# A change to a kernel

A Trainium2 kernel in Tile for eight cores. Each change is traced through the code before it is run; then its result is given, and at the end why.

## The reference

~~~python
import jax, jax.numpy as jnp
from jax import lax
import numpy as np
D_MODEL = 2048
BATCH = 1
SEQ = 1024
DEPTH = 1
CHUNK = 64
MIX_WIDTH = D_MODEL
ATT_WIDTH = MIX_WIDTH // 2
HG_WIDTH = MIX_WIDTH - ATT_WIDTH
ATT_HEAD_DIM = 128
ATT_HEADS = ATT_WIDTH // ATT_HEAD_DIM
ATT_LEFT_CHUNKS = 8
ATT_BAND = ATT_LEFT_CHUNKS + 1
MAX_REL = 128
HG_EXPAND = 128
HG_HEADS = HG_WIDTH // HG_EXPAND
HG_KDIM = HG_EXPAND
HG_FDIM = HG_HEADS * HG_KDIM
HG_VDIM = HG_WIDTH // HG_HEADS
IN_SPLITS = (ATT_WIDTH, ATT_WIDTH, ATT_WIDTH, ATT_WIDTH, HG_FDIM, HG_FDIM, HG_WIDTH, HG_WIDTH)
IN_COLS = sum(IN_SPLITS)
EPS = 1e-6
kernel_name = "hymba_chunkattn_hgrn2_adaln_block"
def _rms(x, g):
    xf = x.astype(jnp.float32)
    y = xf * lax.rsqrt(jnp.mean(xf * xf, axis=-1, keepdims=True) + EPS)
    return (y * g.astype(jnp.float32)).astype(x.dtype)
def _chunk_attention(q, k, v, q_g, k_g, rel_bias):
    B, T, H, dh = q.shape
    N = T // CHUNK
    q = _rms(q, q_g).reshape(B, N, CHUNK, H, dh)
    k = _rms(k, k_g).reshape(B, N, CHUNK, H, dh)
    v = v.reshape(B, N, CHUNK, H, dh)
    pad = ((0, 0), (ATT_LEFT_CHUNKS, 0), (0, 0), (0, 0), (0, 0))
    kp = jnp.pad(k, pad)
    vp = jnp.pad(v, pad)
    band_idx = jnp.arange(N)[:, None] + jnp.arange(ATT_BAND)[None, :]
    kb = kp[:, band_idx].reshape(B, N, ATT_BAND * CHUNK, H, dh)
    vb = vp[:, band_idx].reshape(B, N, ATT_BAND * CHUNK, H, dh)
    scores = jnp.einsum('bnqhd,bnkhd->bnhqk', q, kb).astype(jnp.float32) * (dh ** -0.5)
    qi = jnp.arange(CHUNK)
    kj = jnp.arange(ATT_BAND * CHUNK)
    dist = ATT_LEFT_CHUNKS * CHUNK + qi[:, None] - kj[None, :]
    bias_idx = jnp.clip(dist, -MAX_REL, MAX_REL) + MAX_REL
    bias = rel_bias.astype(jnp.float32)[:, bias_idx]
    valid = (jnp.arange(N)[:, None] + kj[None, :] // CHUNK) >= ATT_LEFT_CHUNKS
    scores = jnp.where(valid[None, :, None, None, :], scores + bias[None, None], -jnp.inf)
    p = jax.nn.softmax(scores, axis=-1).astype(v.dtype)
    out = jnp.einsum('bnhqk,bnkhd->bnqhd', p, vb)
    return out.reshape(B, T, H * dh)
def _hgrn2(q_raw, f_raw, i, lb, o_g):
    B, T, _ = q_raw.shape
    N = T // CHUNK
    out_dtype = i.dtype
    f32 = jnp.float32
    q = jax.nn.silu(q_raw.astype(f32))
    fr = f_raw.astype(f32)
    lb = lb.astype(f32)
    logf = jnp.log(lb + (1.0 - lb) * jax.nn.sigmoid(fr))
    k = (1.0 - lb) * jax.nn.sigmoid(-fr)
    v = i.astype(f32)
    def to_chunks(a, d):
        return a.reshape(B, N, CHUNK, HG_HEADS, d).transpose(1, 0, 3, 2, 4)
    qc, kc, lc = to_chunks(q, HG_KDIM), to_chunks(k, HG_KDIM), to_chunks(logf, HG_KDIM)
    vc = to_chunks(v, HG_VDIM)
    tril = jnp.arange(CHUNK)[:, None] >= jnp.arange(CHUNK)[None, :]
    def step(S, xs):
        qn, kn, vn, ln = xs
        b = jnp.cumsum(ln, axis=2)
        b_last = b[:, :, -1]
        inter = jnp.einsum('bhcd,bhde->bhce', qn * jnp.exp(b), S)
        diff = b[:, :, :, None, :] - b[:, :, None, :, :]
        decay = jnp.exp(jnp.where(tril[None, None, :, :, None], diff, -jnp.inf))
        A = jnp.einsum('bhtd,bhtsd,bhsd->bhts', qn, decay, kn)
        intra = jnp.einsum('bhts,bhse->bhte', A, vn)
        k_dec = kn * jnp.exp(b_last[:, :, None, :] - b)
        S_new = jnp.exp(b_last)[..., None] * S + jnp.einsum('bhsd,bhse->bhde', k_dec, vn)
        return S_new, inter + intra
    S0 = jnp.zeros((B, HG_HEADS, HG_KDIM, HG_VDIM), f32)
    _, o = lax.scan(step, S0, (qc, kc, vc, lc))
    o = o.transpose(1, 0, 3, 2, 4).reshape(B, T, HG_HEADS, HG_VDIM)
    o = _rms(o, o_g)
    return o.reshape(B, T, HG_WIDTH).astype(out_dtype)
def setup_float32(seed: int = 0) -> dict:
    key = jax.random.key(0)
    ks = jax.random.split(key, 16)
    D = D_MODEL
    f32 = jnp.float32
    nrm = lambda k, s: jax.random.normal(k, s, f32)
    return {
        "x": nrm(ks[0], (BATCH, SEQ, D)),
        "c": nrm(ks[1], (BATCH, D)),
        "norm_g": 1.0 + 0.1 * nrm(ks[2], (DEPTH, D)),
        "w_ada": nrm(ks[3], (DEPTH, D, 3 * D)) * D ** -0.5,
        "b_ada": 0.01 * nrm(ks[4], (DEPTH, 3 * D)),
        "w_in": nrm(ks[5], (DEPTH, D, IN_COLS)) * D ** -0.5,
        "q_norm_g": 1.0 + 0.1 * nrm(ks[6], (DEPTH, ATT_HEAD_DIM)),
        "k_norm_g": 1.0 + 0.1 * nrm(ks[7], (DEPTH, ATT_HEAD_DIM)),
        "rel_bias": 0.5 * nrm(ks[8], (DEPTH, ATT_HEADS, 2 * MAX_REL + 1)),
        "lower_bounds": nrm(ks[9], (DEPTH + 1, HG_FDIM)),
        "hg_norm_g": 1.0 + 0.1 * nrm(ks[10], (DEPTH, HG_VDIM)),
        "w_out": nrm(ks[11], (DEPTH, MIX_WIDTH, D)) * MIX_WIDTH ** -0.5,
    }
def reference_float32(x, c, norm_g, w_ada, b_ada, w_in, q_norm_g, k_norm_g, rel_bias,
              lower_bounds, hg_norm_g, w_out):
    B, T, D = x.shape
    lbs = jnp.cumsum(jax.nn.softmax(lower_bounds.astype(jnp.float32), axis=0), axis=0)
    offsets = np.cumsum(IN_SPLITS)[:-1].tolist()
    c_act = jax.nn.silu(c)
    for l in range(DEPTH):
        mod = c_act @ w_ada[l] + b_ada[l]
        shift, scale, gate = jnp.split(mod, 3, axis=-1)
        h = _rms(x, norm_g[l]) * (1.0 + scale[:, None, :]) + shift[:, None, :]
        proj = h @ w_in[l]
        a_q, a_k, a_v, a_z, g_q, g_f, g_i, g_z = jnp.split(proj, offsets, axis=-1)
        hs = (B, T, ATT_HEADS, ATT_HEAD_DIM)
        att = _chunk_attention(a_q.reshape(hs), a_k.reshape(hs), a_v.reshape(hs),
                               q_norm_g[l], k_norm_g[l], rel_bias[l])
        att = att * jax.nn.silu(a_z)
        hg = _hgrn2(g_q, g_f, g_i, lbs[l], hg_norm_g[l]) * jax.nn.silu(g_z)
        y = jnp.concatenate([att, hg], axis=-1) @ w_out[l]
        x = x + gate[:, None, :] * y
    return x
_drawn_inputs = setup_float32
def setup_float32(seed=0):
    import zlib
    import numpy as np
    out = dict(_drawn_inputs(seed))
    spreads = {}
    factors = {'b_ada': 5.985, 'q_norm_g': 8.0, 'k_norm_g': 8.0, 'rel_bias': 3.522, 'lower_bounds': 2.916}
    for name, (base, spread) in spreads.items():
        noise = np.random.default_rng([zlib.crc32(name.encode()), seed]).standard_normal(out[name].shape)
        drawn = base * np.exp(spread * noise) if base else spread * noise
        out[name] = __import__('jax').numpy.asarray(drawn.astype(out[name].dtype))
    for name, factor in factors.items():
        out[name] = (out[name] * factor).astype(out[name].dtype)
    return out
def setup_inputs():
    return {k: jnp.asarray(v).astype(jnp.bfloat16) for k, v in setup_float32(0).items()}
def reference(**inputs):
    out = reference_float32(**{k: v.astype(jnp.float32) for k, v in inputs.items()})
    return jax.tree.map(lambda v: v.astype(jnp.bfloat16), out)
~~~

## The kernel

This version passes the check below.

~~~python
import numpy as np
from concourse import bass, mybir
from concourse.libnrt import PhysicalAddress, get_dma_mask_from_physical, logical_to_physical_core_id
AF = mybir.ActivationFunctionType
ALU = mybir.AluOpType
BF = mybir.dt.bfloat16
F32 = mybir.dt.float32
U8 = mybir.dt.uint8
ALLC = ("core_a", "core_b", "hbm")
EPS = 1e-6
NEG = -1.0e30
PIECES = (1, 1, 2, 2, 2, 2, 2, 2, 2)
SA = 12
KS = 14
HT = 512
WARM0, WARM1, WARM = 6, 8, 1
OUT_GROUPS = ((0, 2), (2, 1), (3, 1), (4, 1), (5, 1), (6, 1), (7, 1))
def input_shard_spec():
    return {"rel_bias": (None, ALLC, None), "lower_bounds": (None, ALLC), "w_ada": (None, ALLC, None), "c": (None, ALLC)}
def _level_masks():
    m = np.zeros((128, 5, 2 * HT // 4), np.uint8)
    s = np.arange(128)[:, None]
    for l in range(5):
        h = 1 << l
        t = np.array([c for c in range(128) if (c // h) % 2 == 1])[None, :]
        ok = (s // (2 * h) == t // (2 * h)) & ((s // h) % 2 == 0)
        m[:, l] = np.tile(ok.astype(np.uint8), (1, 4))
    return m.reshape(128, 5 * 256)
def kernel(tc, ins, outs):
    import ml_dtypes
    nc = tc.nc
    out = outs[0]
    x = ins["x"][0]
    w_in = ins["w_in"][0]
    w_ada = ins["w_ada"][0]
    w_out = ins["w_out"][0]
    groups = [list(range(8))]
    SYNC = mybir.DependencyInfo(mybir.DependencyClass.Sync, mybir.DependencyReason.DATA)
    mask_dram = nc.inline_tensor(_level_masks(), name="lvl_masks")
    ident_dram = nc.inline_tensor(np.eye(128).astype(ml_dtypes.bfloat16), name="ident_c")
    fscr = nc.dram_tensor("bias_scr", [768], BF, kind="Internal")
    ET = mybir.EngineType
    def dep(inst, on, kind=SYNC):
        tc.add_manual_dep(inst.ins, on.ins.name, kind, reason="load behind this instruction")
    def store(cc, g, dst, src, t0, n):
        flat = dst[:].rearrange("p r n c -> p r (n c)")
        for arm in tc.SwitchCoreId([ET.Pool, ET.SP], n=256):
            rank, node = arm.logical % 8, arm.node_id_4
            base = arm.logical - rank
            phys = [logical_to_physical_core_id(base + r, node) for r in range(8)]
            to = PhysicalAddress.from_phys(phys[0], node_id=node)
            masks = [get_dma_mask_from_physical(p, phys[0]) for p in phys]
            if rank:
                inc = masks[rank].bit_count()
                cc.remote_dma(flat[:, rank], src[:].rearrange("p n c -> p (n c)"), remote_sem=cc.sems[g], local_sem=cc.sems[-1], pid=to.pnc, routing_id=to.rid, dma_engine_mask=masks[rank])
                if g == len(OUT_GROUPS) - 1:
                    cc.wait_inc(cc.sems[-1], len(OUT_GROUPS) * inc, acquire_for_writing=[src[:]], block_collective=True)
            else:
                cc.wait_entry_barrier(synchronizes=[flat])
                cc.wait_inc(cc.sems[g], sum(m.bit_count() for m in masks[1:]), acquire=[flat])
                view = out[0].rearrange("(t p) (r c) -> p r t c", p=128, r=8)[:, :, t0:t0 + n, :]
                nc.sync.dma_start(out=view[:, 0], in_=src[:])
                for u in range(n):
                    nc.sync.dma_start(out=view[:, 1:8, u], in_=dst[:, 1:8, u])
    with (
        tc.sbuf_pool(name="const", bufs=1) as cp,
        tc.sbuf_pool(name="big", bufs=1) as bp,
        tc.psum_pool(name="pj", bufs=3, reuse_waits="tile") as pjp,
        tc.psum_pool(name="pw", bufs=3, reuse_waits="tile") as pwp,
        tc.psum_pool(name="psc", bufs=1, reuse_waits="tile") as psc,
    ):
        def pj(shape, dt=F32):
            return pjp.tile(shape, dt, name="pj", tag="pj")
        def pw(shape, dt=F32):
            return pwp.tile(shape, dt, name="pw", tag="pw")
        hpool = tc.sbuf_pool(name="hpool", bufs=1, side="right")
        hp = hpool.__enter__()
        spool = tc.sbuf_pool(name="start", bufs=1)
        sp = spool.__enter__()
        pid = nc.sync.partition_id()
        pidv = nc.vector.partition_id()
        modg = [bp.tile([128, 8, n], F32, name=f"modg{j}") for j, n in enumerate((16, SA, 16, 16 - SA))]
        hg = [hp.tile([128, 8, n, 128], BF, name=f"hg{i}") for i, n in enumerate(PIECES)]
        mixh = [bp.tile([128, 8, HT], BF, name=f"mixh{s}") for s in range(2)]
        mixa = [bp.tile([128, 8, HT], BF, name=f"mixa{s}") for s in range(2)]
        NP = len(PIECES)
        x_sb = sp.tile([128, 2048], BF, name="x_sb")
        xn = sp.tile([128, 16, 128], BF, name="xn")
        prm = sp.tile([2, 128], BF, name="prm")
        prmb = sp.tile([64, 128], BF, name="prmb")
        prm2 = cp.tile([5, 128], BF, name="prm2")
        ident = cp.tile([128, 128], BF, name="ident")
        rb = cp.tile([1, 257], BF, name="rb")
        wm = [sp.tile([128, 2, 2048], BF, name=f"wm{j}") for j in range(2)]
        ws = sp.tile([128, 3, KS, 128], BF, name="ws")
        w_sb = bp.tile([128, 6, 16, 128], BF, name="w_sb")
        w_vi = bp.tile([128, 16, 2, 128], BF, name="w_vi")
        masks = cp.tile([128, 5, 256], U8, name="masks")
        wg = bp.tile([128, 2, 2048], BF, name="wg")
        wo = bp.tile([128, 16, 256], BF, name="wo")
        xr = bp.tile([128, 8, 256], BF, name="xr")
        wav = w_ada.rearrange("(k p) (j c) -> p k j c", p=128, j=3)
        wiv = w_in.rearrange("(k p) (j r s) -> p k j r s", p=128, j=8, r=8)
        TS = {5: 0, 4: 1, 1: 2, 0: 3, 3: 4, 7: 5}
        PA = (5, 4, 1)
        KT = [(hg[i], u) for i, n in enumerate(PIECES) for u in range(n)]
        def load_w(j, k0, k1):
            ks = slice(k0, k1)
            dst = w_vi[:, ks, 0 if j == 2 else 1, :] if j in (2, 6) else w_sb[:, TS[j], ks, :]
            return nc.sync.dma_start(out=dst, in_=wiv[:, ks, j, bass.ds(pid, 1), :].rearrange("p k r s -> p k (r s)"))
        def rhs(k, s):
            t, u = KT[k]
            return t[:, 4 * s:4 * s + 4, u, :]
        def lhs(k, r):
            t, u = KT[k]
            return t[:, r, u, :]
        with tc.collective(
            replica_groups=groups,
            shared_outs=[t[:] for t in (*modg[:2], modg[3], *hg)],
            sems=3 + NP,
        ) as cc:
            sems = list(cc.sems)
            def gather(dst, src, pat, on=None):
                sem = sems.pop()
                inc = cc.remote_dma_broadcast_einops(dst, src, remote_sem=sem, repeat=pat)
                trig = cc.last_trigger
                if on is not None:
                    dep(trig, on)
                cc.wait_inc(sem, inc, acquire=[dst])
                return trig
            start = tc.manual_schedule(engines={ET.PE, ET.DVE, ET.Activation, ET.SP, ET.Pool})
            start.__enter__()
            nc.scalar.preload_act_table_set("natural_log_exp_and_others")
            nc.scalar.dma_start(out=prm[0:2, :], in_=ins["c"].rearrange("o (a p) -> (o a) p", p=128))
            nc.scalar.dma_start(out=wm[1][:, :, 0:256], in_=wav[:, :, 1, 0:256])
            nc.scalar.dma_start(out=ident[:], in_=ident_dram[:, :])
            nc.scalar.dma_start(out=prmb[0:48, :], in_=ins["b_ada"].rearrange("o (a p) -> (o a) p", p=128))
            nc.scalar.dma_start(out=prmb[48:64, :], in_=ins["norm_g"].rearrange("o (a p) -> (o a) p", p=128))
            for i in range(2):
                nc.sync.dma_start(out=x_sb[:, i * 1024:(i + 1) * 1024], in_=x[bass.ds(pid * 128, 128), i * 1024:(i + 1) * 1024])
            nc.sync.dma_start(out=wm[1][:, :, 256:768], in_=wav[:, :, 1, 256:768])
            nc.sync.dma_start(out=wm[1][:, :, 768:SA * 128], in_=wav[:, :, 1, 768:SA * 128])
            for j in PA:
                load_w(j, 0, 2)
            for j in PA[:2]:
                load_w(j, 2, 4)
            warm = sp.tile([128, HT], BF, name="warm")
            nc.vector.memset(warm[:], 0.0)
            ones = cp.tile([128, 128], BF, name="ones")
            nc.vector.memset(ones[:], 1.0)
            epst = cp.tile([128, 1], F32, name="epst")
            nc.vector.memset(epst[:], EPS)
            onef = cp.tile([128, 1], F32, name="onef")
            nc.vector.memset(onef[:], 1.0)
            mhalf = cp.tile([128, 1], F32, name="mhalf")
            nc.vector.memset(mhalf[:], -0.5)
            xt = [pw([128, 4, 128])[:] for _ in range(3)]
            xt.append(pj([128, 4, 128])[:])
            sct = psc.tile([128, 1024], F32, name="sc")
            misc = sct[:, 0:512]
            pprm = sct[:, 512:576].bitcast(BF)
            for i in range(WARM0):
                nc.tensor.matmul(xt[3].rearrange("p a t -> p (a t)"), lhsT=warm[:, 0:128], rhs=warm[:], start=True, stop=True)
            nc.tensor.transpose(pprm[:, 0:2], prm[0:2, :], ident[0:2, 0:2])
            prT = cp.tile([128, 66], F32, name="prT")
            nc.vector.tensor_copy(prT[:, 0:2], pprm[:, 0:2])
            for i in range(WARM1):
                nc.tensor.matmul(xt[3].rearrange("p a t -> p (a t)"), lhsT=warm[:, 0:128], rhs=warm[:], start=True, stop=True)
            def mod_gemv(w, pm, fs, first=True, last=True, o=0):
                for f in fs:
                    for k in range(2):
                        nc.tensor.matmul(pm[:, f - o:f - o + 1], lhsT=w[:, k, f * 128:(f + 1) * 128], rhs=cact[:, k:k + 1], start=(first and f == fs[0] and k == 0), stop=(last and f == fs[-1] and k == 1))
            def mod_send(pm, j, o, n=16):
                m = cp.tile([128, n], F32, name=f"msend{j}")
                return m, nc.vector.tensor_tensor(m[:], pm, b8[:, o:o + n], op=ALU.add)
            def mod_sum(j, m=None):
                if m is None:
                    m = cp.tile([128, 16], F32, name=f"mod{j}")[:]
                nc.vector.tensor_reduce(out=m, in_=modg[j][:].rearrange("p r f -> p f r"), axis=mybir.AxisListType.X, op=ALU.add)
                return m
            xsq = sp.tile([128, 2048], BF, name="xsq")
            ssx = cp.tile([128, 3], F32, name="ssx")
            thc = cp.tile([128, 2], F32, name="thc")
            nc.scalar.activation(thc[:], pprm[:, 0:2], AF.Exp, scale=-1.0)
            nc.scalar.activation(xsq[:, 0:1024], x_sb[:, 0:1024], AF.Square, scale=float(2048 ** -0.5), accum_out=ssx[:, 0:1])
            cact = cp.tile([128, 2], BF, name="cact")
            nc.vector.tensor_scalar(thc[:], thc[:], 1.0, None, op0=ALU.add)
            nc.vector.reciprocal(thc[:], thc[:])
            nc.vector.tensor_tensor(cact[:], thc[:], prT[:, 0:2], op=ALU.mult)
            nc.vector.tensor_tensor_reduce(out=xsq[:, 1024:1536], in0=x_sb[:, 1024:1536], in1=x_sb[:, 1024:1536], scale=1.0 / 2048, scalar=EPS, op0=ALU.mult, op1=ALU.add, accum_out=ssx[:, 1:2])
            nc.scalar.activation(xsq[:, 1536:2048], x_sb[:, 1536:2048], AF.Square, scale=float(2048 ** -0.5), accum_out=ssx[:, 2:3])
            ss01 = cp.tile([128, 1], F32, name="ss01")
            nc.vector.tensor_tensor(ss01[:], ssx[:, 0:1], ssx[:, 1:2], op=ALU.add)
            rsx = cp.tile([128, 1], F32, name="rsx")
            nc.scalar.activation(rsx[:], ssx[:, 2:3], AF.Ln, bias=ss01[:])
            nc.scalar.activation(rsx[:], rsx[:], AF.Exp, scale=-0.5)
            nc.scalar.preload_act_table_set("exp_and_others")
            dhi = cp.tile([128, 128], BF, name="dhi")
            dlo = cp.tile([128, 128], BF, name="dlo")
            b8 = cp.tile([128, 48], F32, name="b8")
            def start_params():
                nc.vector.tensor_copy(prT[:, 2:66], pprm[:, 2:66])
                nc.vector.tensor_scalar(b8[:, 16:32], prT[:, 18:34], 0.125, 0.125, op0=ALU.mult, op1=ALU.add)
            def start_diag():
                nc.vector.tensor_scalar(dhi[:], ident[:], rsx[:], None, op0=ALU.mult)
                nc.vector.scalar_tensor_tensor(dlo[:], ident[:], rsx[:], dhi[:], op0=ALU.mult, op1=ALU.subtract)
            def turn(*aa, part=(0, 1)):
                for i in part:
                    d = (dhi, dlo)[i]
                    for a in aa:
                        nc.tensor.matmul(xt[a % 4][:, a // 4, :], lhsT=x_sb[:, a * 128:(a + 1) * 128], rhs=d[:], start=(i == 0), stop=(i == 1))
            def evac(a, n=1):
                src = xt[a % 4][:, a // 4:a // 4 + n, :]
                dst = xn[:, a:a + 4 * n - 3:4, :]
                if a % 2 == 0:
                    nc.vector.tensor_copy(dst, src)
                else:
                    nc.scalar.copy(dst, src)
            pm1 = misc[:, 0:SA]
            mod_gemv(wm[1], pm1, range(0, 2), last=False)
            nc.tensor.transpose(pprm[:, 2:66], prmb[0:64, :], ident[0:64, 0:64])
            mod_gemv(wm[1], pm1, range(2, 6), first=False, last=False)
            start_params()
            start_diag()
            turn(0, 1, 2, 3)
            mod_gemv(wm[1], pm1, range(6, SA), first=False)
            evac(0)
            msend, msend_i = mod_send(pm1, 1, 16, SA)
            for a in range(1, 4):
                evac(a)
            piece0 = [sum(PIECES[:i]) for i in range(NP + 1)]
            def send_x(i, on=None):
                return gather(hg[i][:], xn[:, piece0[i]:piece0[i + 1], :], "R p a t -> S p R a t", on)
            send_x(0)
            gather(modg[1][:], msend[:], "R p f -> S p R f")
            send_x(1)
            send_x(2)
            frow = cp.tile([1, 768], BF, name="frow")
            brev = sp.tile([128, 640], BF, name="brev")
            bias = cp.tile([128, 640], BF, name="bias")
            for a in range(4, 16, 4):
                turn(*range(a, a + 4))
            for a in (5, 7):
                evac(a, 3)
            dep(load_w(PA[2], 2, 4), msend_i)
            for j in PA:
                load_w(j, 4, 6)
            nc.sync.dma_start(out=rb[:], in_=ins["rel_bias"].rearrange("o h n -> (o h) n"))
            nc.sync.dma_start(out=prm2[3:5, :], in_=ins["lower_bounds"][:, :])
            nc.sync.dma_start(out=prm2[0:1, :], in_=ins["q_norm_g"][:, :])
            nc.sync.dma_start(out=prm2[1:2, :], in_=ins["k_norm_g"][:, :])
            nc.sync.dma_start(out=prm2[2:3, :], in_=ins["hg_norm_g"][:, :])
            nc.scalar.activation(frow[:, 0:256], rb[:, 1:257], AF.Copy, scale=-1.0)
            nc.scalar.activation(frow[:, 256:768], rb[:, 256:257].to_broadcast([1, 512]), AF.Copy, scale=-1.0)
            for i in range(WARM):
                nc.tensor.matmul(sct[:, 512:1024], lhsT=warm[:, 0:128], rhs=warm[:], start=True, stop=True)
            sc_ = cp.tile([128, 16], F32, name="sc_")
            mod_sum(1, sc_[:, 0:SA])
            nc.vector.tensor_tensor(sc_[:, 0:SA], sc_[:, 0:SA], prT[:, 50:50 + SA], op=ALU.mult)
            def scale_w(k0, k1):
                for k in range(k0, k1):
                    nc.vector.tensor_scalar(ws[:, :, k, :], w_sb[:, 0:3, k, :], sc_[:, k:k + 1], None, op0=ALU.mult)
            scale_w(0, 2)
            for j in (0, 32):
                nc.vector.tensor_scalar(b8[:, j:j + 16], prT[:, 2 + j:18 + j], 0.125, None, op0=ALU.mult)
            for a in (4, 6):
                evac(a, 3)
            scale_w(2, 6)
            pf = [pj([128, HT]) for _ in range(2)]
            pq = [pj([128, HT]), pw([128, HT])]
            pk = [pw([128, HT]) for _ in range(2)]
            PAD = ((5, pf), (4, pq), (1, pk))
            bcol = cp.tile([128, 3], F32, name="bcol")
            bhalf = cp.tile([128, 2], F32, name="bhalf")
            def modulate(k):
                t, u = KT[k]
                v = t[:, :, u, :]
                if k not in (11, 13, 15):
                    nc.vector.tensor_scalar(v, v, sc_[:, k:k + 1], sh_[:, k:k + 1], op0=ALU.mult, op1=ALU.add)
                else:
                    nc.scalar.activation(v, v, AF.Identity, bias=sh_[:, k:k + 1], scale=sc_[:, k:k + 1])
            def mm_k(i, k):
                j, dst = PAD[i]
                w = ws[:, i, k, :] if k < KS else w_sb[:, i, k, :]
                return [nc.tensor.matmul(dst[s][:], lhsT=w, rhs=rhs(k, s), start=(k == 0), stop=(k == 15)) for s in range(2)]
            def after(insts, on):
                dep(insts[0], on)
            def head_params():
                pp2 = sct[:, 640:648].bitcast(BF)
                nc.tensor.transpose(pp2[:, 0:5], prm2[0:5, :], ident[0:5, 0:5])
                prT2 = cp.tile([128, 5], F32, name="prT2")
                nc.vector.tensor_copy(prT2[:], pp2[:, 0:5])
                qgf = cp.tile([128, 1], F32, name="qgf")
                nc.vector.tensor_scalar(qgf[:], prT2[:, 0:1], -float(128 ** -0.5), None, op0=ALU.mult)
                kgf = prT2[:, 1:2]
                ogf = cp.tile([128, 1], F32, name="ogf")
                nc.vector.tensor_scalar(ogf[:], prT2[:, 2:3], 0.5, None, op0=ALU.mult)
                lbt = cp.tile([128, 4], F32, name="lbt")
                nc.vector.tensor_tensor(lbt[:, 0:1], prT2[:, 3:4], prT2[:, 4:5], op=ALU.subtract)
                nc.scalar.activation(lbt[:, 0:1], lbt[:, 0:1], AF.Tanh, scale=0.5)
                nc.vector.tensor_scalar(lbt[:, 1:2], lbt[:, 0:1], -0.25, 0.25, op0=ALU.mult, op1=ALU.add)
                nc.vector.tensor_scalar(lbt[:, 2:3], lbt[:, 0:1], 0.25, 0.75, op0=ALU.mult, op1=ALU.add)
                nc.vector.tensor_scalar(lbt[:, 3:4], lbt[:, 1:2], 0.5, None, op0=ALU.mult)
                lbn = cp.tile([128, 1], F32, name="lbn")
                nc.vector.tensor_scalar(lbn[:], lbt[:, 1:2], -0.5, None, op0=ALU.mult)
                return qgf, kgf, ogf, lbt, lbn
            LATE = 14
            for k in range(LATE):
                M = mm_k(0, k)[0]
                for i in (1, 2):
                    mm_k(i, k)
                if k == 0:
                    send_x(3, M)
                    after([load_w(j, 6, 8) for j in PA], M)
                    nc.sync.dma_start(out=fscr[:].unsqueeze(0), in_=frow[:])
                    scale_w(6, 8)
                if k == 1:
                    send_x(4, M)
                    after([load_w(j, 8, 10) for j in PA], M)
                    scale_w(8, 10)
                if k == 2:
                    send_x(5, M)
                    dep(nc.sync.dma_start(out=wm[1][:, :, SA * 128:2048], in_=wav[:, :, 1, SA * 128:2048]), M)
                if k == 7:
                    pm3 = misc[:, 40:56 - SA]
                    mod_gemv(wm[1], pm3, range(SA, 16), o=SA)
                    msend3, _ = mod_send(pm3, 3, 16 + SA, 16 - SA)
                    gather(modg[3][:], msend3[:], "R p f -> S p R f")
                if k == 3:
                    send_x(6, M)
                    dep(nc.sync.dma_start(out=wm[0][:, :, 0:1024], in_=wav[:, :, 0, 0:1024]), M)
                    nc.sync.dma_start(out=wm[0][:, :, 1024:2048], in_=wav[:, :, 0, 1024:2048])
                    for j in PA:
                        load_w(j, 10, 12)
                if k == 4:
                    qgf, kgf, ogf, lbt, lbn = head_params()
                if k == 6:
                    after([load_w(j, 12, 14) for j in PA], M)
                if k == 8:
                    send_x(7, M)
                    scale_w(10, SA)
                    mod_sum(3, sc_[:, SA:16])
                    nc.vector.tensor_tensor(sc_[:, SA:16], sc_[:, SA:16], prT[:, 50 + SA:66], op=ALU.mult)
                    scale_w(SA, KS)
                if k == 9:
                    pm0 = misc[:, 16:32]
                    mod_gemv(wm[0], pm0, range(16))
                    msend0, msend0_i = mod_send(pm0, 0, 0)
                    gather(modg[0][:], msend0[:], "R p f -> S p R f")
                    after([load_w(j, 14, 16) for j in PA], M)
                    nc.sync.dma_start(out=brev[:], in_=bass.AP(fscr, 0, [[1, 128], [1, 640]]))
                if k == 10:
                    last_x = send_x(8, M)
                if k == 11:
                    for k0 in (0, 8):
                        for j in (2, 6):
                            ld = load_w(j, k0, k0 + 8)
                            if k0 == 0 and j == 2:
                                dep(ld, M)
                    nc.gpsimd.tensor_copy(bias[:], brev[:, ::-1])
                    nc.gpsimd.memset(bias[64:128, 0:64], -NEG)
                    nc.gpsimd.memset(bias[0:64, 576:640], -NEG)
                    sh_ = mod_sum(0)
                    shb = cp.tile([128, 16], BF, name="shb")
                    nc.vector.tensor_copy(shb[:], sh_)
                    for a in range(7):
                        modulate(a)
                if k == 12:
                    for i in range(3):
                        for a in range(KS):
                            nc.tensor.matmul(misc[:, 32 + i:33 + i], lhsT=w_sb[:, i, a, :], rhs=shb[:, a:a + 1], start=(i == 0 and a == 0), stop=(i == 2 and a == KS - 1))
                    nc.vector.tensor_copy(bcol[:], misc[:, 32:35])
                    nc.vector.tensor_scalar(bhalf[:], bcol[:, 0:2], 0.5, None, op0=ALU.mult)
                if k == 13:
                    for a in (14, 15, *range(7, 14)):
                        modulate(a)
            dep(nc.sync.dma_start(out=masks[:], in_=mask_dram[:, :].rearrange("p (l f) -> p l f", l=5)), M)
            for j in (0, 7, 3):
                for k0 in (0, 8):
                    load_w(j, k0, k0 + 8)
                if j == 0:
                    nc.sync.dma_start(out=wg[:], in_=wav[:, :, 2, :])
            nc.sync.dma_start(out=wo[:], in_=w_out.rearrange("(k p) (r c) -> p k r c", p=128, r=8)[:, :, bass.ds(pid, 1), :].rearrange("p k r c -> p k (r c)"))
            nc.sync.dma_start(out=xr[:], in_=x.rearrange("(tb p) (r c) -> p tb r c", p=128, r=8)[:, :, bass.ds(pid, 1), :].rearrange("p tb r c -> p tb (r c)"))
            for i in range(3):
                for k in range(LATE, 16):
                    mm_k(i, k)
            start.__exit__(None, None, None)
        with tc.collective(
            replica_groups=groups,
            shared_outs=[t[:] for t in (modg[2], *mixh, mixa[0])],
            sems=4,
        ) as cc:
            sems = list(cc.sems)
            order = tc.manual_schedule(engines={ET.PE})
            order.__enter__()
            spool.__exit__(None, None, None)
            wpool = tc.sbuf_pool(name="work", bufs=2, reuse_waits="tile")
            wp = wpool.__enter__()
            def g4(t, h):
                return t[:].rearrange("p (m w h) -> p m w h", w=2, h=h)
            H = []
            for s in range(2):
                t2 = wp.tile([128, HT], F32, name="t2", tag="t2")
                nc.scalar.activation(t2[:], pf[s][:], AF.Tanh, bias=bhalf[:, 0:1], scale=0.5)
                P = wp.tile([128, HT], F32, name="P")
                nc.vector.tensor_scalar(P[:], t2[:], lbt[:, 1:2], lbt[:, 2:3], op0=ALU.mult, op1=ALU.add)
                kk = wp.tile([128, HT], F32, name="kk")
                nc.vector.tensor_scalar(kk[:], t2[:], lbn[:], lbt[:, 3:4], op0=ALU.mult, op1=ALU.add)
                kb = wp.tile([128, HT], BF, name="kb")
                nc.scalar.copy(kb[:], kk[:])
                Sf = wp.tile([128, HT], F32, name="Sf", tag="Sf")
                nc.gpsimd.memset(Sf[:], 1.0)
                H.append(dict(P=P, kk=kk, kb=kb, Sf=Sf))
            for s in range(2):
                t1 = wp.tile([128, HT], F32, name="t1", tag="t1")
                gate_last = nc.scalar.activation(t1[:], pq[s][:], AF.Tanh, bias=bhalf[:, 1:2], scale=0.5)
                q = wp.tile([128, HT], F32, name="q")
                nc.vector.tensor_scalar(q[:], pq[s][:], bcol[:, 1:2], None, op0=ALU.add)
                nc.vector.scalar_tensor_tensor(q[:], t1[:], 1.0, q[:], op0=ALU.add, op1=ALU.mult)
                qb = wp.tile([128, HT], BF, name="qb")
                nc.scalar.copy(qb[:], q[:])
                H[s].update(q=q, qb=qb, At=wp.tile([128, 4, 128], BF, name="At"))
            kraw = [wp.tile([128, HT], F32, name="kraw", tag="att") for s in range(2)]
            for s in range(2):
                nc.scalar.activation(kraw[s][:], pk[s][:], AF.Identity, bias=bcol[:, 2:3])
            pool_last = []
            def diag(s):
                d = H[s]
                G = pw([128, 4, 128])
                for c in range(4):
                    nc.tensor.matmul(G[:, c, :], lhsT=d["kb"][:, c * 128:(c + 1) * 128], rhs=d["qb"][:, c * 128:(c + 1) * 128], start=True, stop=True)
                nc.vector.tensor_tensor(d["At"][:], G[:], ident[:].unsqueeze(1).to_broadcast([128, 4, 128]), op=ALU.mult)
            def level(s, l):
                d = H[s]
                q, P, kk, At, Sf = d["q"], d["P"], d["kk"], d["At"], d["Sf"]
                h = 1 << l
                m = HT // (2 * h)
                X = wp.tile([128, HT], BF, name="X", bufs=3)
                nc.gpsimd.tensor_tensor(g4(X, h)[:, :, 0, :], g4(kk, h)[:, :, 0, :], g4(Sf, h)[:, :, 0, :], op=ALU.mult)
                nc.vector.tensor_tensor(g4(X, h)[:, :, 1, :], g4(q, h)[:, :, 1, :], g4(P, h)[:, :, 1, :], op=ALU.mult)
                nc.gpsimd.tensor_tensor(g4(Sf, h)[:, :, 0, :], g4(Sf, h)[:, :, 0, :], g4(P, h)[:, :, 1, h - 1:h].to_broadcast([128, m, h]), op=ALU.mult)
                nc.vector.tensor_tensor(g4(P, h)[:, :, 1, :], g4(P, h)[:, :, 1, :], g4(P, h)[:, :, 0, h - 1:h].to_broadcast([128, m, h]), op=ALU.mult)
                G = pw([128, 4, 64])
                for c in range(4):
                    cs = slice(c * 64 // h, (c + 1) * 64 // h)
                    nc.tensor.matmul(G[:, c, :], lhsT=X[:, c * 128:(c + 1) * 128], rhs=g4(X, h)[:, cs, 1, :], start=True, stop=True)
                if l < 5:
                    nc.vector.copy_predicated(
                        At[:].rearrange("p c t -> p (c t)").rearrange("p (m w h) -> p m w h", w=2, h=h)[:, :, 1, :],
                        masks[:, l, :].rearrange("p (m h) -> p m h", h=h),
                        G[:].rearrange("p c t -> p (c t)").rearrange("p (m h) -> p m h", h=h))
                else:
                    for j in range(64 // h):
                        b0 = 2 * h * j
                        nc.scalar.copy(At[b0:b0 + h, :, b0 + h:b0 + 2 * h], G[b0:b0 + h, :, j * h:(j + 1) * h])
            def finish(s):
                d = H[s]
                d["qP"] = qP = wp.tile([128, HT], BF, name="qP")
                nc.vector.tensor_tensor(qP[:], d["q"][:], d["P"][:], op=ALU.mult)
                kS = wp.tile([128, HT], BF, name="kS")
                pool_last.append(nc.gpsimd.tensor_tensor(kS[:], d["kk"][:], d["Sf"][:], op=ALU.mult))
                pks = pw([128, 4, 128], BF)
                for c in range(4):
                    nc.tensor.transpose(pks[:, c, :], kS[:, c * 128:(c + 1) * 128], ident[:])
                d["kST"] = kST = wp.tile([128, 4, 128], BF, name="kST")
                nc.scalar.copy(kST[:], pks[:])
            vi = bp.tile([128, 8, 2, 128], BF, name="vi")
            def state(s):
                d = H[s]
                pd = pw([128, 4, 128])
                for c in range(4):
                    nc.tensor.matmul(pd[:, c, :], lhsT=d["kST"][:, c, :], rhs=vi[:, 4 * s + c, 1, :], start=True, stop=True)
                S = wp.tile([128, 4, 128], F32, name="S", tag="Sf")
                d["S"], d["Sb"] = S, wp.tile([128, 4, 128], BF, name="Sb")
                prev = H[0]["S"][:, 3, :] if s else None
                for c in range(4):
                    if prev is None:
                        nc.vector.tensor_copy(S[:, c, :], pd[:, c, :])
                    else:
                        nc.vector.scalar_tensor_tensor(S[:, c, :], prev, d["P"][:, c * 128 + 127:c * 128 + 128], pd[:, c, :], op0=ALU.mult, op1=ALU.add)
                    prev = S[:, c, :]
                nc.gpsimd.tensor_copy(d["Sb"][:], S[:])
            def sumsq(src):
                sq = wp.tile([128, HT], BF, name="sq")
                nc.scalar.activation(sq[:], src, AF.Square)
                return sq
            norm_last = []
            def rstd(sq):
                p = pw([128, HT])
                nc.tensor.matmul(p[:], lhsT=ones[:], rhs=sq[:], start=True, stop=True)
                r = wp.tile([128, HT], F32, name="r")
                nc.scalar.activation(r[:], p[:], AF.Ln, bias=epst[:], scale=1.0 / 128)
                norm_last.append(nc.scalar.activation(r[:], r[:], AF.Exp, scale=-0.5))
                return r
            def hg_out(s):
                d = H[s]
                po = pw([128, 4, 128])
                for c in range(4):
                    inter = d["Sb"][:, c - 1, :] if c else (H[0]["Sb"][:, 3, :] if s else None)
                    nc.tensor.matmul(po[:, c, :], lhsT=vi[:, 4 * s + c, 1, :], rhs=d["At"][:, c, :], start=True, stop=inter is None)
                    if inter is not None:
                        nc.tensor.matmul(po[:, c, :], lhsT=inter, rhs=d["qP"][:, c * 128:(c + 1) * 128], start=False, stop=True)
                d["po"] = po[:].rearrange("p c t -> p (c t)")
                d["sq"] = sumsq(d["po"])
            def hg_norm(s):
                d = H[s]
                r = rstd(d["sq"])
                d["on"] = on = wp.tile([128, HT], F32, name="on")
                nc.vector.scalar_tensor_tensor(on[:], d["po"], ogf[:], r[:], op0=ALU.mult, op1=ALU.mult)
            kT = bp.tile([128, 2, HT], BF, name="kT")
            qT = bp.tile([128, 2, HT], BF, name="qT")
            kTf = kT[:].rearrange("p s t -> p (s t)")
            att = []
            A = [dict() for _ in range(8)]
            def scores(i_):
                d, (s, c) = A[i_], divmod(i_, 4)
                j0 = max(0, i_ - 4)
                nk = i_ + 1 - j0
                W = nk * 128
                d["j0"], d["nk"] = j0, nk
                sc = psc.tile([128, 1024], F32, name="sc")
                lq = qT[:, s, c * 128:(c + 1) * 128]
                nc.tensor.matmul(sc[:, 0:min(W, 512)], lhsT=lq, rhs=kTf[:, j0 * 128:j0 * 128 + min(W, 512)], start=True, stop=True)
                if W > 512:
                    nc.tensor.matmul(sc[:, 512:W], lhsT=lq, rhs=kTf[:, j0 * 128 + 512:j0 * 128 + W], start=True, stop=True)
                sb = wp.tile([128, 640], F32, name="sb")
                mx = wp.tile([128, 1], F32, name="mx")
                nc.vector.tensor_tensor_reduce(out=sb[:, 0:W], in0=sc[:, 0:W], in1=bias[:, 640 - W:640], scale=1.0, scalar=3.0e38, op0=ALU.add, op1=ALU.min, accum_out=mx[:])
                d["Pm"] = Pm = wp.tile([128, 640], BF, name="Pm", tag="Pm", bufs=3)
                sm = wp.tile([128, 1], F32, name="sm")
                nc.scalar.activation(Pm[:, 0:W], sb[:, 0:W], AF.Exp, scale=-1.0, bias=mx[:], accum_out=sm[:])
                nc.vector.reciprocal(sm[:], sm[:])
                nc.vector.tensor_scalar(Pm[:, 0:W], Pm[:, 0:W], sm[:], None, op0=ALU.mult)
            def probsT(i_):
                d = A[i_]
                nk = d["nk"]
                pt = pw([128, 5, 128], BF)
                for j in range(nk):
                    nc.tensor.transpose(pt[:, j, :], d["Pm"][:, j * 128:(j + 1) * 128], ident[:])
                d["PT"] = PT = wp.tile([128, 5, 128], BF, name="PT")
                if i_ % 2:
                    nc.vector.tensor_copy(PT[:, 0:nk, :], pt[:, 0:nk, :])
                else:
                    nc.scalar.copy(PT[:, 0:nk, :], pt[:, 0:nk, :])
            def values(i_):
                d, (s, c) = A[i_], divmod(i_, 4)
                if c == 0:
                    att.append(wp.tile([128, 4, 128], F32, name="att", tag="att"))
                pa = pw([128, 128])
                for j in range(d["nk"]):
                    nc.tensor.matmul(pa[:], lhsT=vi[:, d["j0"] + j, 0, :], rhs=d["PT"][:, j, :], start=(j == 0), stop=(j == d["nk"] - 1))
                nc.scalar.copy(att[s][:, c, :], pa[:])
            plan = []
            def pump():
                for f in (plan.pop(0) if plan else ()):
                    f()
            def proj(j, s):
                p = pj([128, HT])
                for k in range(16):
                    nc.tensor.matmul(p[:], lhsT=w_sb[:, TS[j], k, :], rhs=rhs(k, s), start=(k == 0), stop=(k == 15))
                    if k % 4 == 3:
                        pump()
                return p
            def preload_ln():
                with tc.issue_after(gate_last.ins):
                    nc.scalar.preload_act_table_set("natural_log_exp_and_others")
            qk = {}
            def qk_sq(j, s, p):
                qk[j, s] = (p, sumsq(p[:]))
            def qk_norm(j, s):
                p, sq = qk[j, s]
                r = rstd(sq)
                dst, g = (kT, kgf) if j == 1 else (qT, qgf[:])
                nc.vector.scalar_tensor_tensor(dst[:, s, :], p[:], g, r[:], op0=ALU.mult, op1=ALU.mult)
            gd = wp.tile([128, 2, 2, 128], BF, name="gd", bufs=1)
            def send_gate():
                pg = pw([128, 16])
                mod_gemv(wg, pg, range(16))
                msend2, _ = mod_send(pg[:], 2, 32)
                gather(modg[2][:], msend2[:], "R p f -> S p R f")
            def make_gate():
                gsum = mod_sum(2)
                gcol = cp.tile([128, 2], F32, name="gcol")
                nc.vector.tensor_copy(gcol[:], gsum[:, bass.ds(pidv * 2, 2)])
                for i in range(2):
                    nc.vector.tensor_scalar(gd[:, 0, i, :], ident[:], gcol[:, i:i + 1], None, op0=ALU.mult)
                    nc.vector.scalar_tensor_tensor(gd[:, 1, i, :], ident[:], gcol[:, i:i + 1], gd[:, 0, i, :], op0=ALU.mult, op1=ALU.subtract)
            def use_gate():
                pg = pw([128, 256])
                for i in range(2):
                    nc.tensor.matmul(pg[:], lhsT=ones[:], rhs=gd[:, i, :, :].rearrange("p i c -> p (i c)"), start=(i == 0), stop=(i == 1))
                gate = cp.tile([128, 256], F32, name="gate")
                nc.scalar.copy(gate[:], pg[:])
                for k in (8, 12, 0, 4):
                    nc.gpsimd.tensor_tensor(wo[:, k:k + 4, :], wo[:, k:k + 4, :], gate[:].unsqueeze(1).to_broadcast([128, 4, 256]), op=ALU.mult)
            from functools import partial as F
            lv = [[F(level, s, l) for s in range(2)] for l in range(7)]
            plan = [[preload_ln, F(qk_sq, 1, 0, kraw[0]), F(qk_sq, 1, 1, kraw[1])], [F(diag, 0)], [F(diag, 1)] + lv[0], [F(qk_norm, 1, 0)] + lv[1], [F(qk_norm, 1, 1)] + lv[2], lv[3], lv[4], []]
            for tp in range(4):
                p = pj([128, 2, 256])
                for u in range(2):
                    for k in range(16):
                        nc.tensor.matmul(p[:, u, :], lhsT=lhs(k, 2 * tp + u), rhs=w_vi[:, k, :, :].rearrange("p j c -> p (j c)"), start=(k == 0), stop=(k == 15))
                    if u == 1:
                        nc.scalar.copy(vi[:, 2 * tp:2 * tp + 2, :, :].rearrange("p u j c -> p u (j c)"), p[:])
                    pump()
            Zp = {}
            def zact(j, s):
                p = Zp[j, s]
                t1 = wp.tile([128, HT], F32, name="t1", tag="t1")
                with tc.issue_after(norm_last[-1].ins):
                    nc.scalar.activation(t1[:], p[:], AF.Tanh, scale=0.5)
                z = wp.tile([128, HT], F32, name="t2", tag="t2")
                nc.vector.scalar_tensor_tensor(z[:], t1[:], 1.0, p[:], op0=ALU.add, op1=ALU.mult)
                Z[j, s] = z
            def mix_h(s):
                m = wp.tile([128, HT], BF, name="mh", tag="m")
                nc.vector.tensor_tensor(m[:], H[s]["on"][:], Z[7, s][:], op=ALU.mult)
                gather(mixh[s][:], m[:], "R p t -> S p R t")
            def mix_a(s):
                m = wp.tile([128, HT], BF, name="ma", tag="m")
                nc.vector.scalar_tensor_tensor(m[:], att[s][:].rearrange("p c t -> p (c t)"), 0.5, Z[3, s][:], op0=ALU.mult, op1=ALU.mult)
                gather(mixa[s][:], m[:], "R p t -> S p R t")
            Z = {}
            plan = [
                [send_gate, F(lv[5][0])], [F(lv[5][1])], [F(lv[6][0])], [F(lv[6][1])],
                [F(finish, 0)], [F(finish, 1), F(qk_norm, 0, 0)], [F(state, 0), make_gate], [F(state, 1), F(scores, 0)],
                [F(hg_out, 0)], [F(qk_norm, 0, 1), F(scores, 1)], [F(hg_norm, 0), F(probsT, 0)], [F(hg_out, 1), F(values, 0)],
                [F(probsT, 1), F(scores, 2)], [F(hg_norm, 1), F(values, 1)], [use_gate, F(scores, 3)], [F(zact, 7, 0), F(mix_h, 0), F(probsT, 2)],
                [F(values, 2), F(scores, 4)], [F(zact, 3, 0), F(probsT, 3)], [F(values, 3), F(scores, 5)], [F(mix_a, 0), F(probsT, 4)],
                [F(zact, 7, 1), F(mix_h, 1), F(values, 4), F(scores, 6)], [F(probsT, 5)], [F(values, 5), F(scores, 7)], [F(probsT, 6)],
            ]
            for s in range(2):
                qk_sq(0, s, proj(0, s))
            for s in range(2):
                for j in (7, 3):
                    Zp[j, s] = proj(j, s)
            zact(3, 1)
        hpool.__exit__(None, None, None)
        opool = tc.sbuf_pool(name="opool", bufs=1, side="right")
        op = opool.__enter__()
        og = [op.tile([128, 8, n, 256], BF, name=f"og{g}") for g, (t0, n) in enumerate(OUT_GROUPS)]
        with tc.collective(
            replica_groups=groups,
            shared_outs=[t[:] for t in (*og, mixa[1])],
            sems=len(OUT_GROUPS) + 2,
            stream="out",
        ) as cc:
            sems = [cc.sems[-2]]
            osend = [bp.tile([128, n, 256], BF, name=f"osend{g}") for g, (t0, n) in enumerate(OUT_GROUPS)]
            pos = [None] * len(OUT_GROUPS)
            def part(g, src, kb_):
                tile0, n = OUT_GROUPS[g]
                if kb_:
                    pos[g] = pj([128, n, 256])
                for u in range(n):
                    s, t0 = (tile0 + u) // 4, (tile0 + u) % 4 * 128
                    for r in range(8):
                        nc.tensor.matmul(pos[g][:, u, :], lhsT=src[s][:, r, t0:t0 + 128], rhs=wo[:, kb_ + r, :], start=(kb_ == 8 and u == 0 and r == 0), stop=(kb_ == 0 and u == n - 1 and r == 7))
            part(0, mixh, 8)
            values(6)
            probsT(7)
            part(0, mixa, 0)
            def emit(g):
                t0, n = OUT_GROUPS[g]
                nc.vector.tensor_tensor(osend[g][:], pos[g][:], xr[:, t0:t0 + n, :], op=ALU.add)
                store(cc, g, og[g], osend[g], t0, n)
            emit(0)
            values(7)
            mix_a(1)
            for g in range(1, len(OUT_GROUPS)):
                part(g, mixh, 8)
                part(g, mixa, 0)
                emit(g)
            order.__exit__(None, None, None)
        opool.__exit__(None, None, None)
        wpool.__exit__(None, None, None)
~~~

## The check

Each version is built for the chip and then run in the instruction-level simulator with its race detector on. The run must end, and the outputs must be finite and agree with the reference within bounds. A version can fail by a data race, a semaphore race, a deadlock, NaN or inf, wrong values, a read of memory that it has not written, or a refusal by the build. The simulator fills memory that was never written with NaN and refuses most reads of bytes that still belong to an earlier tile. Tile gives a tile its slot at its first write; tiles of one tag take their slots in the order in which the code first writes them, while other ready work may be reordered; a deadlock over slots is found when the kernel is built.

## Change 1, to the kernel above

~~~diff
--- before.py
+++ after.py
@@ -13,7 +13,7 @@
 SA = 12
 KS = 14
 HT = 512
-WARM0, WARM1, WARM = 6, 8, 1
+WARM0, WARM1, WARM = 6, 5, 1
 OUT_GROUPS = ((0, 2), (2, 1), (3, 1), (4, 1), (5, 1), (6, 1), (7, 1))
 def input_shard_spec():
     return {"rel_bias": (None, ALLC, None), "lower_bounds": (None, ALLC), "w_ada": (None, ALLC, None), "c": (None, ALLC)}
@@ -87,7 +87,8 @@
         x_sb = sp.tile([128, 2048], BF, name="x_sb")
         xn = sp.tile([128, 16, 128], BF, name="xn")
         prm = sp.tile([2, 128], BF, name="prm")
-        prmb = sp.tile([64, 128], BF, name="prmb")
+        prmb = sp.tile([48, 128], BF, name="prmb")
+        prmg = sp.tile([16, 128], BF, name="prmg")
         prm2 = cp.tile([5, 128], BF, name="prm2")
         ident = cp.tile([128, 128], BF, name="ident")
         rb = cp.tile([1, 257], BF, name="rb")
@@ -135,11 +136,11 @@
             nc.scalar.dma_start(out=wm[1][:, :, 0:256], in_=wav[:, :, 1, 0:256])
             nc.scalar.dma_start(out=ident[:], in_=ident_dram[:, :])
             nc.scalar.dma_start(out=prmb[0:48, :], in_=ins["b_ada"].rearrange("o (a p) -> (o a) p", p=128))
-            nc.scalar.dma_start(out=prmb[48:64, :], in_=ins["norm_g"].rearrange("o (a p) -> (o a) p", p=128))
             for i in range(2):
                 nc.sync.dma_start(out=x_sb[:, i * 1024:(i + 1) * 1024], in_=x[bass.ds(pid * 128, 128), i * 1024:(i + 1) * 1024])
             nc.sync.dma_start(out=wm[1][:, :, 256:768], in_=wav[:, :, 1, 256:768])
             nc.sync.dma_start(out=wm[1][:, :, 768:SA * 128], in_=wav[:, :, 1, 768:SA * 128])
+            nc.sync.dma_start(out=prmg[:], in_=ins["norm_g"].rearrange("o (a p) -> (o a) p", p=128))
             for j in PA:
                 load_w(j, 0, 2)
             for j in PA[:2]:
@@ -199,7 +200,7 @@
             dlo = cp.tile([128, 128], BF, name="dlo")
             b8 = cp.tile([128, 48], F32, name="b8")
             def start_params():
-                nc.vector.tensor_copy(prT[:, 2:66], pprm[:, 2:66])
+                nc.vector.tensor_copy(prT[:, 2:50], pprm[:, 2:50])
                 nc.vector.tensor_scalar(b8[:, 16:32], prT[:, 18:34], 0.125, 0.125, op0=ALU.mult, op1=ALU.add)
             def start_diag():
                 nc.vector.tensor_scalar(dhi[:], ident[:], rsx[:], None, op0=ALU.mult)
@@ -218,16 +219,18 @@
                     nc.scalar.copy(dst, src)
             pm1 = misc[:, 0:SA]
             mod_gemv(wm[1], pm1, range(0, 2), last=False)
-            nc.tensor.transpose(pprm[:, 2:66], prmb[0:64, :], ident[0:64, 0:64])
+            nc.tensor.transpose(pprm[:, 2:50], prmb[:], ident[0:48, 0:48])
             mod_gemv(wm[1], pm1, range(2, 6), first=False, last=False)
             start_params()
             start_diag()
             turn(0, 1, 2, 3)
             mod_gemv(wm[1], pm1, range(6, SA), first=False)
+            nc.tensor.transpose(pprm[:, 50:66], prmg[:], ident[0:16, 0:16])
             evac(0)
             msend, msend_i = mod_send(pm1, 1, 16, SA)
             for a in range(1, 4):
                 evac(a)
+            nc.vector.tensor_copy(prT[:, 50:66], pprm[:, 50:66])
             piece0 = [sum(PIECES[:i]) for i in range(NP + 1)]
             def send_x(i, on=None):
                 return gather(hg[i][:], xn[:, piece0[i]:piece0[i + 1], :], "R p a t -> S p R a t", on)
~~~

### Trace

1. The diff, hunk by hunk.
   - `WARM1` goes from 8 to 5: fewer warm-up matmuls into `xt[3]`, a tile of the pool "pj".
   - `prmb` becomes `[48, 128]`, and a new `prmg` `[16, 128]` BF is taken from `sp`.
   - The `norm_g` load leaves the ACT queue (into `prmb[48:64]`) for the SP queue (into `prmg[:]`), behind the `wm[1]` loads.
   - `start_params` copies `prT[:, 2:50]` instead of `2:66`.
   - The transpose into `pprm[:, 2:66]` is split: `pprm[:, 2:50]` from `prmb`, and later `pprm[:, 50:66]` from `prmg`, placed after the last `mod_gemv(wm[1], ...)`.
   - A DVE copy `prT[:, 50:66]` is added after the `evac` loop.

2. `WARM1`. Each warm matmul has `start=True, stop=True` and writes `xt[3]` from `warm`. `turn(0, 1, 2, 3)` later writes `xt[3][:, 0, :]` with `start=(i == 0)`. Five or eight zero products leave the same state: zeros, bits set. `WARM0` already wrote the tile first, so slot order is unchanged. This is timing only.

3. Tile sizes. `prmb` takes 128 bf16 = 256 bytes per partition whatever its partition count, since the allocator reserves the bytes on all partitions. `prmg` adds 256 bytes per partition to `sp`. Is there space? `sp` holds x_sb 4096, xn 4096, prm 256, prmb 256, wm 2 × 8192 = 16384, ws 3·14·256 = 10752, warm 1024, xsq 4096, brev 1280: about 42240 bytes.
   `bp`: modg (8·16·4 = 512, 8·12·4 = 384, 512, 128) 1536; mixh and mixa 4 × 8192 = 32768; w_sb 24576; w_vi 8192; wg 8192; wo 8192; xr 4096; vi 4096; kT and qT 4096; osend 8 × 512 = 4096. The sum is 99840.
   `hp`: hg 16 × 2048 = 32768. `cp`: masks 1280, frow 1536, bias 1280, rb 514, and small tiles, including gate 1024, near 8 KB.
   The start phase totals roughly 99840 + 32768 + 8500 + 42500 = 183600 bytes, against about 208 KiB = 212992. The work pool replaces `sp` afterwards and does not hold `prmg`. The 256 bytes fit.

4. New DMA. `prmg[:]` is `[16, 128]`; `norm_g` is `(1, 2048)`, and `(o a) p` with p=128 gives 16 × 128. Shapes and dtypes agree, both bf16. It is a plain DMA issued from SP, legal on HWDGE. `norm_g` is not in `input_shard_spec`, so it is whole, as the former load needed. `prmg` is first written here, and it has its own default tag in a bufs=1 pool, so it shares no slot.

5. First transpose. `nc.tensor.transpose(pprm[:, 2:50], prmb[:], ident[0:48, 0:48])`: input is 48 partitions × 128 columns, output is 128 × 48, identity 48 × 48. `prmb[0:48, :]` is written completely by the `b_ada` load, which is 3·2048 = 6144 = 48 × 128. No unwritten partition is read.
   Alignment: `pprm = sct[:, 512:576].bitcast(BF)`; column 2 sits at byte 4 past the base, and 48 elements are even. The PSUM page says a 2-byte transpose writes slots in pairs, correct for unit step, even length and a 4-byte start. That holds.

6. Second transpose. `pprm[:, 50:66]` starts at byte 100, a multiple of 4; 16 elements are even. Input `prmg[:]` is 16 × 128, identity 16 × 16, output 128 × 16. `pprm` has 64·2 = 128 bf16 columns, so 66 is in range. The operands start at partition 0. All legal.

7. Does the second transpose spoil something in its bank? The Trainium skill's PSUM page says a 1- or 2-byte transpose clears the `has_written` bits of the whole bank it touches, leaving data. `sct` is `[128, 1024]` F32, 4096 bytes, two banks: columns 0:512 and 512:1024. `misc` is `sct[:, 0:512]`, the first bank; `pprm` is in the second.
   The open accumulation is `pm1 = misc[:, 0:SA]`, in the first bank, and its last call `mod_gemv(..., range(6, SA), first=False)` has already issued before the transpose. No group in bank two is open: the WARM matmuls into `sct[:, 512:1024]` come later with `start=True`. Data in `pprm[:, 0:50]` is left intact.

8. Is every reader of bank two ordered? `prT[:, 0:2]` is copied by DVE and `thc` computed by ACT (`AF.Exp`) from `pprm[:, 0:2]`, and `start_params` reads `pprm[:, 2:50]` on DVE. PE now writes the same bank again at `pprm[:, 50:66]`. Could that be a bank collision? Tile's bank tracker serializes any same-bank pair of two engines within a tensor, so the transpose waits for those reads. PE order is program order under `manual_schedule`; can the wait cycle? The ACT `Exp` needs the first transpose. `start_params` needs the second transpose, issued earlier on PE. Neither waits on a later PE instruction, so it closes.

9. Does `reuse_waits="tile"` or the DVE order create a cycle? DVE order: `start_params`, `start_diag`, `evac(0)`, `mod_send`, `evac(2)`, then `prT[:, 50:66]`. PE order: gemv, transpose, gemv, `turn`, gemv, transpose, then `turn(4..15)`. The new copy waits for the new transpose, which waits for the SP DMA of `prmg`, queued after `wm[1]` up to 1536, which the preceding gemv already needs.
   The SP queue up to there has no waits on compute: `dep(load_w(PA[2], 2, 4), msend_i)` comes later. `evac(0)` and `mod_send` do not depend on the new transpose, though `mod_send` reads `misc` in the same `sct` tensor. With bank-level tracking that is bank one. Even with a tensor-wide dependency it would wait only for an earlier PE instruction. No cycle.

10. Then the other direction: the later WARM matmuls write `sct[:, 512:1024]`, overwriting `pprm`. The new copy `prT[:, 50:66]` precedes them in code, so the write-after-read is recorded and PE waits for DVE. DVE reaches that copy without needing anything after the `turn(4...)` groups. Closed.

11. Readers of `prT`. Columns 50:66 hold `norm_g`: rows 48–63 of the old transpose landed at 2 + 48 = 50. The new transpose puts row r at 50 + r, the same. Reads: `prT[:, 50:50 + SA]` after `mod_sum(1, ...)`, and `prT[:, 50 + SA:66]` at k == 8, both later than the new copy in code.
    `b8[:, 16:32]` reads `prT[:, 18:34]`, inside 2:50. The loop over j in (0, 32) reads `prT[:, 2:18]` and `prT[:, 34:50]`: the top is 50, inside the first copy. Every column is written before use.

12. Is another name left stale? `prmb[48:64]` appears only in the removed load and transpose. `prmg` is a closed set of one write and one read. The new `prT` copy is PSUM bf16 to SBUF fp32 on DVE, with reads allowed at any dtype. A DVE instruction with one PSUM input is within the rule.

13. Collectives: `send_x`, `gather` and `sems` are untouched and in the same order; the added copy sits before `piece0`. The DVE in-place and ACT orders shed one DMA issue on ACT, and no wait goes with it.

14. Weighing. The riskiest new access is the late `pprm[:, 50:66]` transpose, in a bank with earlier contents and near an open group. It closes because `pm1` lies in the other bank, in `misc = sct[:, 0:512]`, and the group has ended. The indices 50:66 match every consumer, and the move only changes when `norm_g` arrives. The forecast is a pass.

Verdict before the run: it passes the check (chance of passing: 95 in 100).

### Result

The version passed the check.

## Why change 1 passed

A near version gave wrong values:

~~~text
AssertionError: relative error 4.842108e-01 > 2e-2
assert 0.48421076848067135 < 0.02
~~~

From that version to this one:

~~~diff
--- before.py
+++ after.py
@@ -14,5 +14,5 @@
 KS = 14
 HT = 512
-WARM0, WARM1, WARM = 6, 8, 1
+WARM0, WARM1, WARM = 6, 5, 1
 OUT_GROUPS = ((0, 2), (2, 1), (3, 1), (4, 1), (5, 1), (6, 1), (7, 1))
 def input_shard_spec():
@@ -231,4 +231,5 @@
             for a in range(1, 4):
                 evac(a)
+            nc.vector.tensor_copy(prT[:, 50:66], pprm[:, 50:66])
             piece0 = [sum(PIECES[:i]) for i in range(NP + 1)]
             def send_x(i, on=None):
@@ -258,5 +259,4 @@
                 nc.tensor.matmul(sct[:, 512:1024], lhsT=warm[:, 0:128], rhs=warm[:], start=True, stop=True)
             sc_ = cp.tile([128, 16], F32, name="sc_")
-            nc.vector.tensor_copy(prT[:, 50:66], pprm[:, 50:66])
             mod_sum(1, sc_[:, 0:SA])
             nc.vector.tensor_tensor(sc_[:, 0:SA], sc_[:, 0:SA], prT[:, 50:50 + SA], op=ALU.mult)
~~~

The weak point is the lifetime of `pprm = sct[:, 512:576].bitcast(BF)`. Its bf16 columns 50:66 are fp32 columns 537:545 of `sct`, and the later loop `for i in range(WARM): nc.tensor.matmul(sct[:, 512:1024], lhsT=warm[:, 0:128], rhs=warm[:], start=True, stop=True)` overwrites them. `warm` is memset to 0.0 and `WARM` is 1, so that one matmul leaves zeros.

This version keeps `nc.vector.tensor_copy(prT[:, 50:66], pprm[:, 50:66])` before that loop, just after the `evac` loop. Tile then records the matmul's write as following the copy's read.

In the near version the copy stood after the loop, before `mod_sum(1, sc_[:, 0:SA])`. Its read is ordered after the warm matmul, so it takes zeros. `prT[:, 50:66]` is `norm_g`; it multiplies both parts of `sc_`, so the normalised input drops out of the projections and only the shift path and residual survive. That is a finite result, matching "relative error 4.842108e-01 > 2e-2". No race or unwritten read arises, since every access is ordered and written.

Tile's dependencies follow program order, so a read written after an overwrite gets the new contents. In the kernel before the change, `start_params` copied columns 2:66 before the loop.

The trace in hindsight. Step 10 decided it: it names the matmul into `sct[:, 512:1024]` and the copy that precedes it in code. Step 14 instead ranks the late transpose near an open group as riskiest; the near run broke at step 10's place. Step 1 is loose in "the last `mod_gemv(wm[1], ...)`": a later call, `mod_gemv(wm[1], pm3, range(SA, 16), o=SA)`, stands at `k == 7`; the transpose follows only the last one into `pm1`. Step 8 counts from the `prm` transpose, which the ACT `Exp` needs, so its "second transpose" is the `prmb` one, called the first in step 5. `start_params` reads `pprm[:, 2:50]`, from the `prmb` transpose, so the no-cycle conclusion stands. The space sums recount to 42240 and 99840. The pass settles the doubts on space, on a wait cycle and on the split columns. It does not settle the bank-collision doubt of step 8 on a chip (not run).

To carry over. When a late copy is split off from a PSUM tile whose columns a dummy warm-up matmul later overwrites, check that the copy is written before that matmul in the code, because the dependency tracker will faithfully order a misplaced read behind the overwrite.
